# A change to a kernel

A Trainium2 kernel in Tile. Each change is traced through the code before it is run; then its result is given, and at the end why.

## The inputs

From the reference program:

~~~python
D_MODEL = 1024
BATCH = 1
SEQ = 1024
DEPTH = 2
EXPAND = 2
D_INNER = EXPAND * D_MODEL
N_MEM = 256
EPS = 1e-6
NEG = -1e30
BIG = 1e30
POOL_WINDOWS = (2, 4, 8, 16)
POOL_WIDTH = 3 * D_INNER // 8
POOL_GROUP = POOL_WIDTH // len(POOL_WINDOWS)
RET_HEADS = 4
RET_DK = 128
RET_DV = 192
RET_CHUNK = 128
ROPE_BASE = 10000.0
MEM_HEADS = 4
MEM_DH = 128
MEM_WIDTH = MEM_HEADS * MEM_DH
NSA_HEADS = 12
NSA_KV = 2
NSA_HPG = NSA_HEADS // NSA_KV
NSA_DH = 128
CMP_BLOCK = 32
CMP_STRIDE = 16
CMP_HIDDEN = 256
SLC_BLOCK = 64
SLC_TOPK = 8
WINDOW = 512
NSA_QBLOCK = 32
REL_BUCKETS = 32
REL_MAX_DIST = 128
EVEN_SPLITS = (POOL_WIDTH, RET_HEADS * RET_DK, RET_HEADS * RET_DK, RET_HEADS * RET_DV, MEM_WIDTH, D_INNER)
ODD_SPLITS = (NSA_HEADS * NSA_DH,) + (NSA_KV * NSA_DH,) * 6 + (3 * NSA_HEADS, MEM_WIDTH, D_INNER)
EVEN_COLS = sum(EVEN_SPLITS)
ODD_COLS = sum(ODD_SPLITS)
kernel_name = 'hybrid_pool_retention_nsa_memory'
_drawn_inputs = setup_inputs
def setup_inputs(seed: int = 0) -> dict:
    key = jax.random.key(seed)
    ks = jax.random.split(key, 20)
    n_even = (DEPTH + 1) // 2
    n_odd = DEPTH // 2
    def nrm(k, shape, scale):
        return scale * jax.random.normal(k, shape, jnp.float32)
    return {
        'x': nrm(ks[0], (BATCH, SEQ, D_MODEL), 1.0),
        'mem': nrm(ks[1], (BATCH, N_MEM, D_MODEL), 1.0),
        'norm_g': 1.0 + nrm(ks[2], (DEPTH, D_MODEL), 0.05),
        'final_g': 1.0 + nrm(ks[3], (D_MODEL,), 0.05),
        'mem_norm_g': 1.0 + nrm(ks[4], (D_MODEL,), 0.05),
        'rel_bias': nrm(ks[5], (REL_BUCKETS, NSA_HEADS), 0.5),
        'ev_w_in': nrm(ks[6], (n_even, D_MODEL, EVEN_COLS), D_MODEL ** -0.5),
        'ev_pool_w': nrm(ks[7], (n_even, len(POOL_WINDOWS), POOL_GROUP, POOL_GROUP), POOL_GROUP ** -0.5),
        'ev_pool_scale': 1.0 + nrm(ks[8], (n_even, POOL_WIDTH), 0.1),
        'ev_w_mem_kv': nrm(ks[9], (n_even, D_MODEL, 2 * MEM_WIDTH), D_MODEL ** -0.5),
        'ev_w_out': nrm(ks[10], (n_even, D_INNER, D_MODEL), D_INNER ** -0.5),
        'od_w_in': nrm(ks[11], (n_odd, D_MODEL, ODD_COLS), D_MODEL ** -0.5),
        'od_cmp_pe': nrm(ks[12], (n_odd, 2, CMP_BLOCK, NSA_DH), 0.1),
        'od_cmp_w1': nrm(ks[13], (n_odd, 2, CMP_BLOCK * NSA_DH, CMP_HIDDEN), (CMP_BLOCK * NSA_DH) ** -0.5),
        'od_cmp_b1': nrm(ks[14], (n_odd, 2, CMP_HIDDEN), 0.01),
        'od_cmp_w2': nrm(ks[15], (n_odd, 2, CMP_HIDDEN, NSA_DH), CMP_HIDDEN ** -0.5),
        'od_w_mem_kv': nrm(ks[16], (n_odd, D_MODEL, 2 * MEM_WIDTH), D_MODEL ** -0.5),
        'od_w_out': nrm(ks[17], (n_odd, D_INNER, D_MODEL), D_INNER ** -0.5),
    }
def setup_inputs(seed=0):
    import zlib
    import numpy as np
    out = dict(_drawn_inputs(seed))
    spreads = {}
    factors = {'mem_norm_g': 8.0, 'od_cmp_pe': 4.62, 'od_cmp_b1': 64.0, 'rel_bias': 5.909}
    for name, (base, spread) in spreads.items():
        noise = np.random.default_rng([zlib.crc32(name.encode()), seed]).standard_normal(out[name].shape)
        drawn = base * np.exp(spread * noise) if base else spread * noise
        out[name] = __import__('jax').numpy.asarray(drawn.astype(out[name].dtype))
    for name, factor in factors.items():
        out[name] = (out[name] * factor).astype(out[name].dtype)
    return out
~~~

## The kernel

This version passes the check below. Parts that the changes do not touch are left out, as marked.

~~~python
import math
from contextlib import ExitStack
import numpy as np
import concourse.bass as bass
import concourse.tile as tile
from concourse import mybir
F32 = mybir.dt.float32
F32R = mybir.dt.float32r
AF = mybir.ActivationFunctionType
OP = mybir.AluOpType
AX = mybir.AxisListType
PSUM = bass.MemoryType.PSUM
DRAM = bass.MemoryType.DRAM
D = 1024
T = 1024
HT = 512
NMEM = 256
EPS = 1e-6
NEG = -1e30
BIG = 1e30
LOW = -3e38
SCALE = 128.0 ** -0.5
RET_V = 192
NCMP = 63
# ... lines 25 to 31 stand in the diff
PW = 6
LOG_G = [math.log(1.0 - 2.0 ** (-5.0 - h)) for h in range(4)]
def net(tc, a, out, dbg=None):
    nc = tc.nc
    pe, act, dve, pool, sp = nc.tensor, nc.scalar, nc.vector, nc.gpsimd, nc.sync
    ctx = ExitStack()
    cst = ctx.enter_context(tc.tile_pool(name="cst", bufs=1))
    sm = ctx.enter_context(tc.tile_pool(name="sm", bufs=4))
    dr = ctx.enter_context(tc.tile_pool(name="dr", bufs=1, space=DRAM))
    tmp = ctx.enter_context(tc.tile_pool(name="tmp", bufs=1))
    cur = {}
    banks = {}
    def psum(name, **tags):
        old = cur.pop("cm", None)
        if old is not None:
            old.__exit__(None, None, None)
        cm = tc.tile_pool(name=name, bufs=1, space=PSUM, reuse_waits="tile")
# ... lines 49 to 52 left out
    def bank(tag, shape=(128, HT)):
        if tag not in banks:
            tag = ALIAS[tag]
        return cur["ps"].tile(list(shape), F32, name="ps_" + tag, tag=tag, bufs=banks[tag])
    def split(hi, lo, src, scale=None, eng=None):
# ... lines 58 to 71 left out
    def wraw(src, n=1024):
        r = cur["wp"].tile([128, cur["wn"]], F32, name="wr", tag="wr", bufs=cur["wr"])
        d = r[:, :n]
        sp.dma_start(d if len(src.shape) == 2 else d.rearrange("p (k m) -> p k m", k=src.shape[1]), src)
        return r
    def whl(src, eng=None):
        n = src.shape[-1]
        h = cur["wp"].tile([128, HT], F32R, name="wh", tag="wh", bufs=cur["wh"])
        l = cur["wp"].tile([128, HT], F32R, name="wl", tag="wl", bufs=cur["wh"])
        split(h[:, :n], l[:, :n], src, eng=eng)
        return h, l
    def wload(src, n=1024, eng=None):
        r = wraw(src, n)
        return [whl(r[:, i:min(n, i + HT)], eng) for i in range(0, n, HT)]
    def gemm(o, w, x, nk=8, c=128, start=True, stop=True, k0=0):
        for k in range(nk):
            e = (k0 + k) * c
            wh, wl = w[e // HT]
            e %= HT
            mm3(o, wh[:, e:e + c], wl[:, e:e + c], x[k][0], x[k][1],
                start and k == 0, stop and k == nk - 1)
    gains = cst.tile([128, 4, 8], F32, name="c_gains")
    sp.dma_start(gains, a["gains"])
    ones = cst.tile([128, 128], F32, name="ones")
# ... lines 96 to 99 left out
    def transpose(o, x, k=128):
        pe.transpose(o, x, ident[:k, :k])
    def add_square(acc, x, n, first, eng=None):
        if first:
            act.activation(acc, x, AF.Square)
        else:
            sq = tmp.tile([128, n], F32, name="sq", tag="uf", bufs=2)
            act.activation(sq, x, AF.Square)
            (eng or dve).tensor_tensor(acc, acc, sq, OP.add)
    def rstd_of(acc, n, keep=None):
        nt = n // 128
        ss = bank("t")
        for t in range(nt):
            pe.matmul(ss[:, t:t + 1], acc[:, t * 128:(t + 1) * 128], ones[:, 0:1], start=True, stop=True)
        return rstd_col(ss, nt, keep)
    def rstd_col(ss, nt, keep=None):
        rs = sm.tile([128, 4], F32, name="rs")
        dve.tensor_scalar(rs[:, :nt], ss[:, :nt], 1.0 / D, EPS, OP.mult, OP.add)
        rr = cst.tile([128, 4], F32, name="rrk" + keep) if keep else sm.tile([128, 4], F32, name="rr", bufs=2)
        pool.tensor_tensor(rr[:, :nt], rs[:, :nt], mhalf[:, :nt], OP.pow)
        return rr
    def spread(rr, n, raw=False, r=None):
        nt = n // 128
        rb = bank("t")
        dg = tmp.tile([128, nt, 128], F32, name="dg", tag="uf", bufs=2)
        for t in range(nt):
            dve.tensor_scalar(dg[:, t], ident, rr[:, t:t + 1], None, OP.mult)
            if raw:
                pe.matmul(rb[:, t * 128:(t + 1) * 128], ones, dg[:, t], start=True, stop=True)
        if raw:
            return rb
        pe.matmul(rb[:, :n], ones, dg.rearrange("p a b -> p (a b)"), start=True, stop=True)
        if r is None:
            r = cur["late"].tile([128, n], F32, name="rb", tag="rb")
        act.copy(r, rb[:, :n])
        return r
    def rstd_rows(acc, n, raw=False):
        rr = rstd_of(acc, n)
        return spread(rr, n, raw), rr
    U_ORDER = ("T3", "T1", "T2", "B22", "B21", "B11", "T4")
    def u_pool(uo, names=U_ORDER[:-1]):
        return {nm: [[uo.tile([128, HT], F32R, name=f"{nm}{k}{s}", tag=f"{nm}{k}{s}") for s in "hl"] for k in range(4)]
# ... lines 142 to 161 stand in the diff
                split(*U[("B11", "B21", "", "B22")[2 * f + k // 4]][k % 4], x[f][k])
    def u_sums(U, uo, x):
        for k in range(4):
            b11, b12, b22 = x[0][k], x[1][k], x[1][k + 4]
            dve.tensor_tensor(b11, b12, b11, OP.subtract)
            pool.tensor_tensor(b12, b22, b12, OP.subtract)
            dve.tensor_tensor(b22, b22, b11, OP.subtract)
            split(*U["T2"][k], b22)
        for k in range(4):
            split(*U["T3"][k], x[1][k], eng=(dve, pool)[k % 2])
        for k in range(4):
            split(*U["T1"][k], x[0][k], eng=(dve, pool)[k % 2])
        U["T4"] = u_late(uo)
        for k in range(4):
            pool.tensor_tensor(x[0][k + 4], x[0][k + 4], x[1][k + 4], OP.subtract)
            split(*U["T4"][k], x[0][k + 4])
    def product(o, w, x, start):
        for k in range(4):
# ... lines 180 to 186 stand in the diff
        S = [wp.tile([128, HT], F32, name=f"ws{i}", tag="ws", bufs=cur["ws"]) for i in range(4)]
        pool.tensor_tensor(S[0], rb[:, lo], rb[:, hi], OP.add)
# ... lines 189 to 197 stand in the diff
            return t
        def done(m, f, src, t):
            c = p_.tile([128, HT], F32, name="sc", tag="sc", bufs=cur["sc"])
            if scale == 1.0:
                dve.tensor_tensor(c, src, t, OP.add)
            else:
# ... lines 204 to 215 stand in the diff
        u3 = held(pa, "u3")
        pb = bank("b")
# ... lines 218 to 224 stand in the diff
            done(0, 1, pb, u2)
        pending.append(last)
    def flush():
# ... lines 228 to 238 stand in the diff
            x = r[:, (k % 4) * NMEM:(k % 4 + 1) * NMEM]
            s = slots[k // 2][k % 2]
            uh, ul = s[:, :NMEM], s[:, NMEM:]
            act.activation(uh, x, AF.Copy, scale=gains[:, 3, k:k + 1])
            dve.scalar_tensor_tensor(ul, x, gains[:, 3, k:k + 1], uh.bitcast(F32), OP.mult, OP.subtract)
            if first:
                add_square(acc, x, NMEM, k == 0)
# ... lines 246 to 251 stand in the diff
            gemm(o[:, :NMEM], w, u)
            if not memst:
                sp.dma_start(ident, a["ident"])
                memst["rr"] = rstd_of(acc, NMEM, "m")
                memst["rb"] = spread(memst["rr"], NMEM, r=cur["wp"].tile([128, NMEM], F32, name="mrb"))
# ... lines 257 to 262 stand in the diff
            for kk in range(2):
                k = 2 * c + kk
                for m in range(2):
                    mm3(o2[m], u[k][0][:, m * 128:(m + 1) * 128], u[k][1][:, m * 128:(m + 1) * 128],
                        w[kk][0], w[kk][1], k == 0, k == 7)
        for m in range(2):
# ... lines 269 to 275 stand in the diff
        t = p_.tile([128, 2, NMEM], F32, name="mkr", tag="xq", bufs=2)
        sp.dma_start(t[:, 0], kv[0][h])
        for m in range(2):
            sp.dma_start(t[:, 1, m * 128:(m + 1) * 128], kv[1][m][:, h * 128:(h + 1) * 128])
        split(mk[:, 0], mk[:, 1], t[:, 0])
        v = t[:, 1].rearrange("p (m d) -> p m d", m=2)
        split(mv[:, :, 0], mv[:, :, 1], v)
        return mk, mv
    def mem_att(x, mk, mv, p_, bufs=1, pbufs=2):
        qh = p_.tile([128, HT], F32R, name="xqh", tag="xqh", bufs=bufs)
        ql = p_.tile([128, HT], F32R, name="xql", tag="xql", bufs=bufs)
        split(qh, ql, x, SCALE)
        pr = p_.tile([128, 4, NMEM], F32, name="mp", tag="mp", bufs=bufs)
        for t2 in range(2):
            s = bank("s", (128, 2, NMEM))
# ... lines 291 to 293 left out
            mx = sm.tile([128, 2], F32, name="mmx")
# ... lines 295 to 315 left out
    def make_y(p_, src, s1, scal, tag=None, bufs=0):
        y = p_.tile([128, HT], F32, name="yf", tag=tag, bufs=bufs) if tag else s1
        dve.scalar_tensor_tensor(y, src, scal, s1, OP.mult, OP.mult)
        return y
    def split_y(p_, y, bufs, eng=None, tag="yhl"):
        yh = p_.tile([128, HT], F32R, name="yh", tag=tag, bufs=bufs)
        yl = p_.tile([128, HT], F32R, name="yl", tag=tag, bufs=bufs)
        split(yh, yl, y, eng=eng)
        return yh, yl
    def dram2(nm, n):
        return [[dr.tile([128, HT], F32, name=f"{nm}{k}_{f}") for f in range(2)] for k in range(n)]
    def fetch(p_, src, tag, bufs, name="zl"):
        t = p_.tile([128, HT], F32, name=name, tag=tag, bufs=bufs)
        sp.dma_start(t, src)
        return t
    def store(*dst):
        def sink(m, f, c, o, scale=1.0):
            if o is not None:
                act.activation(c, o, AF.Copy, scale=scale)
            sp.dma_start(dst[m][f], c)
        return sink
    def gate_sink(p_, *dst):
        def sink(m, f, c, o, scale=1.0):
            z = c if o is None else o
            th = p_.tile([128, HT], F32, name="th", tag="th", bufs=cur["th"])
            act.activation(th, z, AF.Tanh, scale=0.5)
# ... lines 342 to 348 stand in the diff
    cur["wp"] = wpx.enter_context(tc.tile_pool(name="wp", bufs=1, side="right"))
    cur.update(wn=1024, wr=2, wh=5, ws=4, hs=4, sc=3, th=1)
    psum("ps0", a=2, b=1, c=1, s=2, t=2)
    mkv = {}
# ... lines 353 to 454 stand in the diff
        sp.dma_start(corr, a["corr"])
        invw = pp.tile([128, 6], F32, name="c_invw")
        sp.dma_start(invw, a["invw"])
        psc = pp.tile([128, 6], F32, name="c_psc")
        sp.dma_start(psc, a["psc"])
        for hf in range(2):
            for p in range(2):
                pooled = []
                for j in range(3):
                    t = 3 * p + j
                    z = pp.tile([128, 16 + HT], F32, name="z", tag="z", bufs=2)
                    if hf == 0:
                        dve.memset(z[:, :16], 0.0)
                    else:
                        sp.dma_start(z[:, :16], zd["za"][t][0][:, HT - 16:])
                    sp.dma_start(z[:, 16:], zd["za"][t][hf])
                    w_of = {0: (1, 1), 1: (1, 2), 2: (2, 2), 3: (3, 3), 4: (3, 4), 5: (4, 4)}[t]
                    c = z
                    for lev in range(1, max(w_of) + 1):
                        nxt = pp.tile([128, 16 + HT], F32, name="sw", tag="sw", bufs=2)
                        d = 1 << (lev - 1)
                        lo = (2 << (lev - 1)) - 1
                        pool.tensor_tensor(nxt[:, lo:], c[:, lo:], c[:, lo - d:16 + HT - d], OP.add)
                        if lev > min(w_of):
                            pool.tensor_copy(nxt[0:64, 16:], c[0:64, 16:])
# ... lines 480 to 486 stand in the diff
                    split(ph, pl, pf)
                    pooled.append((ph, pl))
                w = wload(a["ev_pool"][p], 896)
                blk = 0
                for j in range(3):
                    f = 3 * p + j
                    ks = (0, 1) if j == 0 else (0, 1, 2) if j == 1 else (1, 2)
# ... lines 494 to 586 stand in the diff
        for ct in range(8):
            if ct == 0 and grp == 0:
                for m in range(4):
                    y = p_.tile([128, HT], F32, name="ymr", tag="ya", bufs=ya)
                    sp.dma_start(y, ymd[m][hf])
                    ys[12 + m] = y
            if ct == 0:
                yy = [split_y(p_, ys[f], 8) for f in order]
            w = wload(a["od_out"][grp, ct], 512, pool)
            o = bank("mm")
            gemm(o, w, yy, nk=4)
            xr = p_.tile([128, HT], F32, name="oxr", tag="xr", bufs=2)
            sp.dma_start(xr, (oacc[grp - 1] if grp else hd)[ct][hf])
            keep = grp == 3 and hf == 1
            t = p_.tile([128, HT], F32, name="oho", tag=f"Ps{ct % 4}" if keep else "ho", bufs=PB if keep else ho)
            dve.tensor_tensor(t, o, xr, OP.add)
            if grp < 3 or (ct < 4 and not keep):
                sp.dma_start(oacc[grp][ct][hf], t)
            if grp == 3:
                if ct == 0:
                    acc = cur["late"].tile([128, HT], F32, name="facc", tag="acc")
# ... lines 608 to 613 left out
        if grp == 3:
            rb, _ = rstd_rows(acc, HT, keep)
# ... lines 616 to 633 left out
    def rel_tables():
        with tc.tile_pool(name="rbp", bufs=1, reuse_waits="tile") as rbp:
# ... lines 636 to 655 left out
    def compress():
        with tc.tile_pool(name="cmpp", bufs=1, reuse_waits="tile") as cq:
# ... lines 658 to 708 left out
    def select():
        with tc.tile_pool(name="cp", bufs=1, reuse_waits="tile") as cp:
# ... lines 711 to 721 left out
            for g in range(2):
                imp = cp.tile([128, 8, 64], F32, name="imp", tag="imp", bufs=1)
                for hh in range(6):
# ... lines 725 to 727 left out
                    dst = bass.AP(tensor=B.tensor, offset=B.offset + 64, ap=[B.ap[0], [72, 7], [1, 15]])
# ... lines 729 to 736 left out
                    sc = cp.tile([128, 8, 64], F32, name="sc", tag="sc", bufs=1)
                    dve.tensor_tensor(sc, s, B, OP.add)
                    mx = sm.tile([128, 8], F32, name="cmx")
# ... lines 740 to 766 left out
                for i in range(4):
# ... lines 768 to 771 left out
                    dve.tensor_scalar(smask[g][:, i], s2, -2.9e38, NEG, OP.is_gt, OP.mult)
    def gates_in(p_):
        w = wload(a["od_gl"], 288)
        for f in range(2):
            o = bank("s")
            if f == 0:
                gemm(o[:36], w, U["B11"] + U["B21"], c=36)
            else:
                gemm(o[:36], w, U["B11"], nk=4, c=36, stop=False)
                gemm(o[:36], w, U["T1"], nk=4, c=36, start=False, stop=False)
                gemm(o[:36], w, U["B22"], nk=4, c=36, start=False, k0=4)
            gt = tmp.tile([36, HT], F32, name="gt", tag="uf", bufs=2)
            act.copy(gt, o[:36])
            b = bank("t", (128, 4, 36))
            for n in range(4):
                transpose(b[:, n], gt[:, n * 128:(n + 1) * 128], 36)
            act.activation(gts[:, 4 * f:4 * f + 4], b, AF.Tanh, scale=0.5)
# ... lines 789 to 809 stand in the diff
        for i in (12, 14):
            gate_pair(i)
        proj_pair("ks", 0)
        with tc.tile_pool(name="mx1", bufs=1, reuse_waits="tile") as mp_:
            g = mem_heads(mp_, "od", zo["xq"], sgd, ymd)
            for nm in ("kw", "vs", "vw", 0, 2, 4, 6, 8, 10):
                next(g, None)
                if isinstance(nm, str):
                    proj_pair(nm, 0)
                else:
                    gate_pair(nm)
            flush()
            drain(g)
    uox.close()
    wpx.close()
    psum("ps4", mm=2, s=2, t=3, o=1)
    kvp = ctx.enter_context(tc.tile_pool(name="kvp", bufs=1, reuse_waits="tile"))
    at0 = ctx.enter_context(tc.tile_pool(name="at0", bufs=1, reuse_waits="tile"))
# ... lines 828 to 832 left out
            KT[br, g] = [kvp.tile([128, T], F32R, name=f"k{br}{g}{x}") for x in "hl"]
            VN[br, g] = [kvp.tile([128, 8, 128], F32R, name=f"v{br}{g}{x}") for x in "hl"]
# ... lines 835 to 852 left out
    with ExitStack() as oc:
        at = oc.enter_context(tc.tile_pool(name="at", bufs=1, reuse_waits="tile"))
        cur["wp"] = oc.enter_context(tc.tile_pool(name="wp2", bufs=1, side="right", reuse_waits="tile"))
        cur.update(wn=512, wr=2, wh=2)
        def scores(hf, h, res):
# ... lines 858 to 860 left out
            src = frd[h]
# ... lines 862 to 989 left out
        ys = [{}, {}]
# ... lines 991 to 1001 left out
        for n, (hf, h) in enumerate(units):
# ... lines 1003 to 1070 left out
        cur = tp // 64
# ... lines 1072 to 1083 left out
    def cols(w, lo, n, width=128):
# ... lines 1085 to 1091 left out
    ev, od = g["ev_w_in"][0], g["od_w_in"][0]
    for nm, n in (("za", 6), ("q", 4), ("k", 4), ("v", 6), ("xq", 4), ("gate", 16)):
        a["ev_" + nm] = cols(ev, EV[nm], n)
    for nm, n in (("q", 12), ("kc", 2), ("vc", 2), ("ks", 2), ("vs", 2), ("kw", 2), ("vw", 2), ("xq", 4), ("gate", 16)):
        a["od_" + nm] = cols(od, OD[nm], n)
    a["od_gl"] = cols(od, OD["gl"], 1, 36)[0]
    for pre in ("ev", "od"):
# ... lines 1099 to 1115 left out
        for j, ks in enumerate(((0, 1), (0, 1, 2), (1, 2))):
# ... lines 1117 to 1140 left out
~~~

## The check

Each version is built for the chip and then run in the instruction-level simulator with its race detector on. The run must end, and the outputs must be finite and agree with the reference within bounds. A version can fail by a data race, a semaphore race, a deadlock, NaN or inf, wrong values, a read of memory that it has not written, or a refusal by the build. The simulator fills memory that was never written with NaN and refuses most reads of bytes that still belong to an earlier tile. Tile gives a tile its slot at its first write; tiles of one tag take their slots in the order in which the code first writes them, while other ready work may be reordered; a deadlock over slots is found when the kernel is built.

## Change 1, to the kernel above

~~~diff
--- before.py
+++ after.py
@@ -25,7 +25,7 @@
 POOL_WINDOWS = (2, 4, 8, 16)
 EV = dict(za=0, q=768, k=1280, v=1792, xq=2560, gate=3072)
 OD = dict(q=0, kc=1536, vc=1792, ks=2048, vs=2304, kw=2560, vw=2816, gl=3072, xq=3108, gate=3620)
-EV_ORDER = ((12, 13, 14, 15, 6, 7, 8, 9), (10, 11, 0, 1, 2, 3, 4, 5))
+EV_ORDER = ((12, 13, 14, 15, 0, 1, 2, 3), (4, 5, 6, 7, 8, 9, 10, 11))
 HO = 4
 ALIAS = dict(mm="s", o="s")
 PB = 2
@@ -142,20 +142,8 @@
                 for nm in names}
     def u_late(uo):
         return [[uo.tile([128, HT], F32R, name=f"T4{k}{s}", tag=f"T4{k}{s}") for s in "hl"] for k in range(4)]
-    def u_half(U, p_, x, src, gi, f, rr=None):
-        for k in range(8):
-            x[f][k] = p_.tile([128, HT], F32, name=f"x{f}{k}")
-            sp.dma_start(x[f][k], src[k])
-        if rr is None:
-            ss = bank("t")
-            for k in range(8):
-                sq = tmp.tile([128, HT], F32, name="sq", tag="uf", bufs=2)
-                act.activation(sq, x[f][k], AF.Square)
-                for t in range(4):
-                    pe.matmul(ss[:, t:t + 1], sq[:, t * 128:(t + 1) * 128], ones[:, 0:1],
-                              start=k == 0 and t == 0, stop=k == 7, skip_group_check=True)
-            rr = rstd_col(ss, 4)
-        rb = spread(rr, HT, r=p_.tile([128, HT], F32, name="rb", tag="rb", bufs=2))
+    def u_half(U, x, gi, f, rr, rb):
+        rb = spread(rr, HT, r=rb)
         for k in range(8):
             dve.scalar_tensor_tensor(x[f][k], x[f][k], gains[:, gi, k:k + 1], rb, OP.mult, OP.mult)
             if f == 0 or k >= 4:
@@ -180,7 +168,23 @@
             c = slice(k * 128, (k + 1) * 128)
             mm3(o, w[0][:, c], w[1][:, c], x[k][0], x[k][1], start and k == 0, k == 3, not start)
     pending = []
-    def strassen(U, sa, sb, sink, p_, scale=1.0):
+    def early(U, sa, sink, hold, out_t, scale=1.0):
+        ra = wraw(sa)
+        pa = bank("a")
+        product(pa, whl(ra[:, :HT], pool), U["B11"], True)
+        t = hold()
+        act.activation(t, pa, AF.Copy, scale=scale)
+        pc = bank("c")
+        product(pc, whl(ra[:, HT:], pool), U["B21"], True)
+        d = dr.tile([128, HT], F32, name=f"p1d{len(kept)}")
+        kept.append(d)
+        sp.dma_start(d, t)
+        c = out_t()
+        dve.scalar_tensor_tensor(c, pc, scale, t, OP.mult, OP.add)
+        sink(0, 0, c, None)
+        return d
+    kept = []
+    def strassen(U, sa, sb, sink, p_, scale=1.0, p1d=None):
         wp = cur["wp"]
         ra, rb = wraw(sa), wraw(sb)
         lo, hi = slice(0, HT), slice(HT, 1024)
@@ -189,9 +193,13 @@
         pool.tensor_tensor(S[1], S[0], ra[:, lo], OP.subtract)
         pool.tensor_tensor(S[2], ra[:, lo], rb[:, lo], OP.subtract)
         pool.tensor_tensor(S[3], ra[:, hi], S[1], OP.subtract)
+        def hold(nm):
+            return p_.tile([128, HT], F32, name=nm, tag="hs", bufs=cur["hs"])
         def held(src, nm):
-            t = p_.tile([128, HT], F32, name=nm, tag="hs", bufs=cur["hs"])
-            if scale == 1.0:
+            t = hold(nm)
+            if p1d is not None:
+                dve.scalar_tensor_tensor(t, src, scale, p1, OP.mult, OP.add)
+            elif scale == 1.0:
                 act.copy(t, src)
             else:
                 act.activation(t, src, AF.Copy, scale=scale)
@@ -204,12 +212,16 @@
                 dve.scalar_tensor_tensor(c, src, scale, t, OP.mult, OP.add)
             sink(m, f, c, None)
         pa = bank("a")
-        product(pa, whl(ra[:, lo]), U["B11"], True)
-        p1 = held(pa, "p1")
-        pc = bank("c")
-        product(pc, whl(ra[:, hi], pool), U["B21"], True)
-        done(0, 0, pc, p1)
-        product(pa, whl(S[1]), U["T2"], False)
+        if p1d is None:
+            product(pa, whl(ra[:, lo]), U["B11"], True)
+            p1 = held(pa, "p1")
+            pc = bank("c")
+            product(pc, whl(ra[:, hi], pool), U["B21"], True)
+            done(0, 0, pc, p1)
+        else:
+            p1 = hold("p1")
+            sp.dma_start(p1, p1d)
+        product(pa, whl(S[1]), U["T2"], p1d is not None)
         u2 = held(pa, "u2")
         flush()
         product(pa, whl(S[2]), U["T3"], False)
@@ -218,7 +230,10 @@
         product(pb, whl(S[0]), U["T1"], True)
         done(1, 1, pb, u3)
         product(pa, whl(rb[:, hi], pool), U["T4"], False)
-        sink(1, 0, p_.tile([128, HT], F32, name="sc", tag="sc", bufs=cur["sc"]), pa, scale)
+        if p1d is None:
+            sink(1, 0, p_.tile([128, HT], F32, name="sc", tag="sc", bufs=cur["sc"]), pa, scale)
+        else:
+            done(1, 0, pa, p1)
         s4 = whl(S[3])
         def last():
             product(pb, s4, U["B22"], False)
@@ -228,11 +243,9 @@
         while pending:
             pending.pop(0)()
     memst = {}
-    def mem_kv(pre, p_, slots):
+    def mem_kv(pre, acc, slots):
         u = []
         first = not memst
-        if first:
-            acc = p_.tile([128, NMEM], F32, name="macc")
         for k in range(8):
             if k % 4 == 0:
                 r = wraw(a["memT"][k:k + 4].rearrange("k p m -> p k m"))
@@ -246,6 +259,7 @@
             u.append((uh, ul))
         kd = [dr.tile([128, NMEM], F32, name=f"{pre}mkd{h}") for h in range(4)]
         vd = [dr.tile([128, HT], F32, name=f"{pre}mvd{m}") for m in range(2)]
+        mkv[pre] = kd, vd
         for h in range(4):
             w = wload(a[pre + "_mk"][h])
             o = bank("s")
@@ -257,6 +271,7 @@
             t = tmp.tile([128, HT], F32, name="mkx", tag="uf", bufs=2)
             dve.tensor_tensor(t[:, :NMEM], o[:, :NMEM], memst["rb"], OP.mult)
             sp.dma_start(kd[h], t[:, :NMEM])
+        yield
         o2 = [bank("s"), bank("s")]
         for c in range(4):
             w = wload(a[pre + "_mv"][c])
@@ -269,7 +284,7 @@
             t = tmp.tile([128, HT], F32, name="mvx", tag="uf", bufs=2)
             act.activation(t, o2[m], AF.Copy, scale=memst["rr"][:, m:m + 1])
             sp.dma_start(vd[m], t)
-        return kd, vd
+        yield
     def load_mkv(kv, h, p_, bufs):
         mk = p_.tile([128, 2, NMEM], F32R, name="mk", tag="mk", bufs=bufs)
         mv = p_.tile([128, 2, 2, 128], F32R, name="mv", tag="mv", bufs=bufs)
@@ -342,7 +357,6 @@
             dve.scalar_tensor_tensor(c, th, 1.0, z, OP.add, OP.mult)
             sp.dma_start(dst[m][f], c)
         return sink
-    hp_ = dram2("hp", 8)
     hd = dram2("hd", 8)
     zd = {nm: dram2("z" + nm, n) for nm, n in (("za", 6), ("q", 4), ("k", 4), ("v", 6), ("xq", 4), ("gate", 16))}
     wpx = ExitStack()
@@ -353,102 +367,107 @@
     yd = dram2("ye", 16)
     uox = ExitStack()
     uo = uox.enter_context(tc.tile_pool(name="uo0", bufs=1, side="right", reuse_waits="tile"))
-    with tc.tile_pool(name="up0", bufs=1, reuse_waits="tile") as p_:
-        U = u_pool(uo)
-        mkv["ev"] = mem_kv("ev", p_, u_late(uo))
-        x = [{}, {}]
-        for f in range(2):
-            u_half(U, p_, x, [a["xT"][k][:, f * HT:(f + 1) * HT] for k in range(8)], 0, f)
-        u_sums(U, uo, x)
-    def gate_of(p_, f, hf, tag="s1", bufs=1):
-        return fetch(p_, zd["gate"][f][hf], tag, bufs, "s1")
-    def keep_y(f, hf, y):
-        sp.dma_start(yd[f][hf], y)
+    stx = ExitStack()
+    st = stx.enter_context(tc.tile_pool(name="st0", bufs=1, reuse_waits="tile"))
+    mixd = dram2("mx", 16)
+    def wtile(nm):
+        return cur["wp"].tile([128, HT], F32, name=nm, tag="ws", bufs=cur["ws"])
     def mem_heads(p_, pre, xq, gate, dst, bufs=1, pbufs=1):
         for h in range(4):
             mk, mv = load_mkv(mkv[pre], h, p_, 1)
             for f in range(2):
                 o = mem_att(fetch(p_, xq[h][f], "xq", 2), mk, mv, p_, bufs, pbufs)
-                s1 = fetch(p_, gate[12 + h][f], "xq", 2, "s1")
-                sp.dma_start(dst[h][f], make_y(p_, o, s1, 0.5))
+                if gate is None:
+                    y = p_.tile([128, HT], F32, name="mo", tag="xq", bufs=2)
+                    act.copy(y, o)
+                else:
+                    y = make_y(p_, o, fetch(p_, gate[12 + h][f], "xq", 2, "s1"), 0.5)
+                sp.dma_start(dst[h][f], y)
                 yield
     def retention(rp):
+        def slot(i, shape=(128, HT), nm=None):
+            return rp.tile(list(shape), F32, name=nm or f"rt{i}", tag=f"f{i}")
         rv = rp.tile([128, 8], F32, name="c_rv")
         sp.dma_start(rv, a["rv"])
         for p in range(2):
             retm = rp.tile([128, 2, 128], F32, name="retm", tag="retm")
             sp.dma_start(retm, a["retm"][:, 2 * p:2 * p + 2])
-            R = [None] * 2
+            R = [slot(9 + hh, (128, 2, RET_V), f"R{hh}") for hh in range(2)]
+            nr = [0, 0]
             for hf in range(2):
-                rope = rp.tile([128, 2, HT], F32, name="rope", tag="rope")
-                sp.dma_start(rope, a["rope"][:, :, hf * HT:(hf + 1) * HT])
-                vn = rp.tile([128, 4, 384], F32, name="vn", tag="vn")
+                rope = [slot(j, nm="rope") for j in range(2)]
+                for j in range(2):
+                    sp.dma_start(rope[j], a["rope"][:, j, hf * HT:(hf + 1) * HT])
+                vn = rp.tile([128, 4, 384], F32, name="vn", tag="g0")
                 for j in range(3):
-                    vt = fetch(rp, zd["v"][3 * p + j][hf], "rA", 2)
+                    vt = slot(2 + j % 2, nm="vt")
+                    sp.dma_start(vt, zd["v"][3 * p + j][hf])
                     b = bank("t", (128, 4, 128))
                     for n in range(4):
                         transpose(b[:, n], vt[:, n * 128:(n + 1) * 128])
                     act.copy(vn[:, :, j * 128:(j + 1) * 128], b)
-                rns = [rp.tile([128, 384], F32, name=f"rn{n}", tag=f"rn{n}") for n in range(4)]
+                rn = rp.tile([128, 4, 384], F32, name="rn", tag="g1")
                 yield
                 for hh in range(2):
                     h = 2 * p + hh
                     rots = []
                     for nm in ("q", "k"):
-                        A = fetch(rp, zd[nm][h][hf], "rA", 2)
-                        B = rp.tile([128, HT], F32, name="rB", tag="rB", bufs=1)
-                        r = rp.tile([128, HT], F32, name="rot" + nm, tag="rot" + nm, bufs=1)
-                        dve.tensor_tensor(r, A, rope[:, 0], OP.mult)
-                        dve.tensor_tensor(B[0:64], A[64:128], rope[64:128, 1], OP.mult)
-                        dve.tensor_tensor(B[64:128], A[0:64], rope[0:64, 1], OP.mult)
+                        A = slot(2 + (nm == "k"), nm="rA")
+                        sp.dma_start(A, zd[nm][h][hf])
+                        B = slot(4, nm="rB")
+                        r = slot(5 + (nm == "k"), nm="rot" + nm)
+                        dve.tensor_tensor(r, A, rope[0], OP.mult)
+                        dve.tensor_tensor(B[0:64], A[64:128], rope[1][64:128], OP.mult)
+                        dve.tensor_tensor(B[64:128], A[0:64], rope[1][0:64], OP.mult)
                         pool.tensor_tensor(r, r, B, OP.add)
                         rots.append(r)
                     qT, kT = rots
                     b = bank("t", (128, 4, 128))
                     for n in range(4):
                         transpose(b[:, n], kT[:, n * 128:(n + 1) * 128])
-                    kn = rp.tile([128, 4, 128], F32, name="kn", tag="kn")
+                    kn = slot(7, (128, 4, 128), "kn")
                     act.activation(kn, b, AF.Copy, scale=rv[:, h:h + 1])
                     b = bank("s", (128, 4, 128))
                     for n in range(4):
                         c = slice(n * 128, (n + 1) * 128)
                         pe.matmul(b[:, n], kT[:, c], qT[:, c], start=True, stop=True)
-                    am = rp.tile([128, 4, 128], F32, name="am", tag="am")
+                    am = slot(8, (128, 4, 128), "am")
                     dve.tensor_tensor(am, b, retm[:, hh][:, None, :].to_broadcast([128, 4, 128]), OP.mult)
                     vs_ = slice(hh * RET_V, (hh + 1) * RET_V)
                     for n in range(4):
                         o = bank("s")
                         c = slice(n * 128, (n + 1) * 128)
-                        pe.matmul(o[:, :RET_V], am[:, n], vn[:, n, vs_], start=True, stop=R[hh] is None)
-                        if R[hh] is not None:
-                            pe.matmul(o[:, :RET_V], qT[:, c], R[hh], start=False, stop=True)
+                        old = R[hh][:, nr[hh] % 2]
+                        pe.matmul(o[:, :RET_V], am[:, n], vn[:, n, vs_], start=True, stop=nr[hh] == 0)
+                        if nr[hh]:
+                            pe.matmul(o[:, :RET_V], qT[:, c], old, start=False, stop=True)
                         if not (hf == 1 and n == 3):
                             kv = bank("t")
                             pe.matmul(kv[:, :RET_V], kn[:, n], vn[:, n, vs_], start=True, stop=True)
-                            Rn = rp.tile([128, RET_V], F32, name=f"R{hh}", tag=f"R{hh}", bufs=2)
-                            if R[hh] is None:
+                            nr[hh] += 1
+                            Rn = R[hh][:, nr[hh] % 2]
+                            if nr[hh] == 1:
                                 act.copy(Rn, kv[:, :RET_V])
                             else:
-                                dve.scalar_tensor_tensor(Rn, R[hh], math.exp(LOG_G[h] * 128), kv[:, :RET_V],
+                                dve.scalar_tensor_tensor(Rn, old, math.exp(LOG_G[h] * 128), kv[:, :RET_V],
                                                          OP.mult, OP.add)
-                            R[hh] = Rn
-                        st = sm.tile([128, 6], F32, name="st")
+                        st_ = sm.tile([128, 6], F32, name="st")
                         ag = sm.tile([128, 2], F32, name="ag")
-                        dve.bn_stats(st, o[:, :RET_V])
-                        dve.bn_aggr(ag, st)
+                        dve.bn_stats(st_, o[:, :RET_V])
+                        dve.bn_aggr(ag, st_)
                         vv = sm.tile([128, 1], F32, name="vv")
                         dve.tensor_tensor(vv, ag[:, 1:2], rv[:, 4 + h:5 + h], OP.add)
                         rr = sm.tile([128, 1], F32, name="lr")
                         pool.tensor_tensor(rr, vv, mhalf[:, :1], OP.pow)
-                        dve.tensor_scalar(rns[n][:, vs_], o[:, :RET_V], ag[:, 0:1], rr, OP.subtract, OP.mult)
+                        dve.tensor_scalar(rn[:, n, vs_], o[:, :RET_V], ag[:, 0:1], rr, OP.subtract, OP.mult)
                     yield
                 for j in range(3):
-                    f = 6 + 3 * p + j
-                    s1 = gate_of(rp, f, hf, "rA", 2)
                     b = bank("t")
                     for n in range(4):
-                        transpose(b[:, n * 128:(n + 1) * 128], rns[n][:, j * 128:(j + 1) * 128])
-                    keep_y(f, hf, make_y(rp, b, s1, 0.5))
+                        transpose(b[:, n * 128:(n + 1) * 128], rn[:, n, j * 128:(j + 1) * 128])
+                    t = slot(2 + j % 2, nm="ro")
+                    act.copy(t, b)
+                    sp.dma_start(mixd[6 + 3 * p + j][hf], t)
                 yield
     def pooling(pp):
         corr = pp.tile([128, 6, 16], F32, name="c_corr")
@@ -480,7 +499,7 @@
                         c = nxt
                     if hf == 0:
                         dve.tensor_tensor(c[:, 16:32], c[:, 16:32], corr[:, t], OP.mult)
-                    pf = tmp.tile([128, HT], F32, name="pf", tag="uf", bufs=2)
+                    pf = pp.tile([128, HT], F32, name="pf", tag="pf", bufs=1)
                     dve.scalar_tensor_tensor(pf, c[:, 16:], invw[:, t:t + 1], z[:, 16:], OP.mult, OP.subtract)
                     ph = pp.tile([128, HT], F32R, name="pfh", tag="pfh", bufs=3)
                     pl = pp.tile([128, HT], F32R, name="pfl", tag="pfl", bufs=3)
@@ -494,93 +513,165 @@
                     o = bank("s")
                     gemm(o, w, [pooled[k] for k in ks], nk=len(ks), k0=blk)
                     blk += len(ks)
-                    pa = pp.tile([128, HT], F32, name="pa", tag="pa", bufs=1)
+                    pa = pp.tile([128, HT], F32, name="pa", tag="pa", bufs=2)
                     act.activation(pa, o, AF.Copy, scale=psc[:, f:f + 1])
-                    keep_y(f, hf, make_y(pp, pa, gate_of(pp, f, hf), 0.5))
+                    sp.dma_start(mixd[f][hf], pa)
                 yield
     def drain(g):
         for _ in g:
             pass
-    with tc.tile_pool(name="st0", bufs=1, reuse_waits="tile") as p_:
-        def ev_pair(nm, i):
-            sa, sb = a["ev_" + nm][i], a["ev_" + nm][i + 1]
-            d0, d1 = zd[nm][i], zd[nm][i + 1]
-            strassen(U, sa, sb, gate_sink(p_, d0, d1) if nm == "gate" else store(d0, d1), p_)
-        for nm, i in (("xq", 0), ("xq", 2), ("gate", 12), ("gate", 14), ("v", 0)):
+    def mix_sink(i):
+        def sink(m, f, c, o, scale=1.0):
+            z = c if o is None else o
+            th = st.tile([128, HT], F32, name="th", tag="th", bufs=cur["th"])
+            act.activation(th, z, AF.Tanh, scale=0.5)
+            dve.scalar_tensor_tensor(c, th, 1.0, z, OP.add, OP.mult)
+            dve.scalar_tensor_tensor(c, c, 0.5, fetch(tmp, mixd[i + m][f], "uf", 2, "mix"), OP.mult, OP.mult)
+            sp.dma_start(yd[i + m][f], c)
+        return sink
+    def ev_pair(nm, i, p1d=None):
+        strassen(U, a["ev_" + nm][i], a["ev_" + nm][i + 1],
+                 mix_sink(i) if nm == "gate" else store(zd[nm][i], zd[nm][i + 1]), st, p1d=p1d)
+    ahead = [("xq", 0), ("xq", 2), ("za", 0), ("za", 2), ("za", 4), ("v", 0)]
+    kd = {}
+    with tc.tile_pool(name="up0", bufs=1, reuse_waits="tile") as p_:
+        U = u_pool(uo)
+        mem = mem_kv("ev", wtile("macc")[:, :NMEM], u_late(uo))
+        next(mem)
+        x = [{}, {}]
+        for f in range(2):
+            acc = wtile("xacc")
+            for k in range(8):
+                x[f][k] = p_.tile([128, HT], F32, name=f"x{f}{k}")
+                sp.dma_start(x[f][k], a["xT"][k][:, f * HT:(f + 1) * HT])
+                add_square(acc, x[f][k], HT, k == 0, (dve, pool)[f])
+            u_half(U, x, 0, f, rstd_of(acc, HT), wtile("rb"))
+            if f == 0:
+                drain(mem)
+                for nm, i in ahead:
+                    kd[nm, i] = early(U, a["ev_" + nm][i], store(zd[nm][i], zd[nm][i + 1]),
+                                      lambda: st.tile([128, HT], F32, name="p1", tag="hs", bufs=cur["hs"]),
+                                      lambda: st.tile([128, HT], F32, name="sc", tag="sc", bufs=cur["sc"]))
+        u_sums(U, uo, x)
+    for nm, i in ahead[:2]:
+        ev_pair(nm, i, kd[nm, i])
+    with tc.tile_pool(name="mx0", bufs=1, reuse_waits="tile") as mp_:
+        flush_at = ahead[2:]
+        g = mem_heads(mp_, "ev", zd["xq"], None, mixd[12:])
+        for n, (nm, i) in enumerate(flush_at):
+            ev_pair(nm, i, kd[nm, i])
+            next(g)
+            next(g)
+        drain(g)
+    with tc.tile_pool(name="pp", bufs=1, reuse_waits="tile") as pp:
+        g = pooling(pp)
+        for nm, i in (("v", 2), ("v", 4), ("q", 0), ("k", 0)):
             ev_pair(nm, i)
-        with tc.tile_pool(name="mx0", bufs=1, reuse_waits="tile") as mp_:
-            g = mem_heads(mp_, "ev", zd["xq"], zd["gate"], [yd[12 + h] for h in range(4)])
-            for nm, i in (("v", 2), ("v", 4), ("q", 0), ("k", 0), ("gate", 6), ("gate", 8)):
-                next(g, None)
-                ev_pair(nm, i)
-            drain(g)
-        ev_pair("q", 2)
-        with tc.tile_pool(name="rp0", bufs=1, reuse_waits="tile") as rp:
-            g = retention(rp)
-            next(g, None)
-            for nm, i in (("k", 2), ("gate", 10), ("za", 0), ("za", 2), ("za", 4), ("gate", 0), ("gate", 2), ("gate", 4)):
-                next(g, None)
-                ev_pair(nm, i)
-                next(g, None)
-            flush()
-            drain(g)
+            next(g)
+        drain(g)
+    fxx = ExitStack()
+    fx = fxx.enter_context(tc.tile_pool(name="fx", bufs=1, reuse_waits="tile"))
+    g = retention(fx)
+    for nm, i in (("q", 2), ("k", 2), ("gate", 0), ("gate", 2), ("gate", 4), ("gate", 12), ("gate", 14)):
+        ev_pair(nm, i)
+        next(g)
+        next(g)
+    drain(g)
+    def halves(t):
+        return [t[:, j] for j in range(3)]
+    def y_in(hl, src):
+        h, l = hl
+        sp.dma_start(l.bitcast(F32), src)
+        act.copy(h, l.bitcast(F32))
+        dve.tensor_tensor(l, l.bitcast(F32), h.bitcast(F32), OP.subtract)
+        return hl
+    ev_pair("gate", 6)
+    cells = [fx.tile([128, HT], F32R, name=f"yA{i}", tag=f"f{i}") for i in range(10)]
+    cells += halves(fx.tile([128, 3, HT], F32R, name="yA10", tag="g0"))
+    cells += halves(fx.tile([128, 3, HT], F32R, name="yA13", tag="g1"))
+    yA0 = [y_in((cells[2 * k], cells[2 * k + 1]), yd[EV_ORDER[0][k]][0]) for k in range(8)]
+    ev_pair("gate", 8)
+    ev_pair("gate", 10)
+    flush()
     uox.close()
+    uox = ExitStack()
+    uo = uox.enter_context(tc.tile_pool(name="uoA", bufs=1, side="right", reuse_waits="tile"))
+    U = u_pool(uo, ("B11", "B21"))
+    tags = ["hs"] * 4 + ["sc"] * 3 + ["th"]
+    X = [[st.tile([128, HT], F32, name=f"h0{k}", tag=tags[k], bufs=cur[tags[k]]) for k in range(8)], None]
     rh = []
-    upx = ExitStack()
-    up = upx.enter_context(tc.tile_pool(name="up1", bufs=1, reuse_waits="tile"))
-    X = [{}, {}]
-    with ExitStack() as ec:
-        ep = ec.enter_context(tc.tile_pool(name="ep", bufs=1, reuse_waits="tile"))
-        def out_tile(ct, hf, w, ys, first):
-            o = bank("a")
-            gemm(o, w, ys)
-            xr = fetch(ep, a["xT"][ct][:, hf * HT:(hf + 1) * HT] if first else hp_[ct][hf], "xr", 2, "xr")
-            dve.tensor_tensor(xr, o, xr, OP.add)
-            sp.dma_start((hp_ if first else hd)[ct][hf], xr)
-            return xr
-        with tc.tile_pool(name="g0", bufs=1, side="right", reuse_waits="tile") as gp:
-            with tc.tile_pool(name="pp", bufs=1, side="right", reuse_waits="tile") as pp:
-                g = pooling(pp)
-                ys = [[split_y(gp, fetch(tmp, yd[f][hf], "uf", 2, "yr"), 32) for f in EV_ORDER[0]] for hf in range(2)]
-                for ct in range(8):
-                    w = wload(a["ev_out"][0, ct])
-                    for hf in range(2):
-                        out_tile(ct, hf, w, ys[hf], True)
-                    if ct % 2 == 0:
-                        next(g, None)
-                drain(g)
-        uox = ExitStack()
-        uo = uox.enter_context(tc.tile_pool(name="uoA", bufs=1, side="right", reuse_waits="tile"))
-        U = u_pool(uo, ("B11", "B21"))
+    with tc.tile_pool(name="yq", bufs=1, side="right", reuse_waits="tile") as yq:
+        def y_group(grp, hf, tag):
+            return [y_in([yq.tile([128, HT], F32R, name=f"y{x}", tag=f"{tag}{k}{x}") for x in "hl"],
+                         yd[EV_ORDER[grp][k]][hf]) for k in range(8)]
+        def y_out(ct, hf, o, acc):
+            x = X[hf][ct]
+            dve.tensor_tensor(x, o, x, OP.add)
+            sp.dma_start(hd[ct][hf], x)
+            sq = tmp.tile([128, HT], F32, name="sq", tag="uf", bufs=2)
+            if ct == 0:
+                act.activation(acc, x, AF.Square)
+            else:
+                act.activation(sq, x, AF.Square)
+                pool.tensor_tensor(acc, acc, sq, OP.add)
+        yB = y_group(1, 0, "B")
+        yA1 = None
         for hf in range(2):
-            ys = [split_y(ep, fetch(tmp, yd[f][hf], "uf", 2, "yr"), 16) for f in EV_ORDER[1]]
-            acc = ep.tile([128, HT], F32, name="hacc", tag="hacc", bufs=1)
+            if hf:
+                X[1] = [fx.tile([128, HT], F32, name=f"h1{k}", tag=f"f{k}") for k in range(8)]
+                yB = y_group(1, 1, "B")
+            ys = [yA1 if hf else yA0, yB]
+            acc = wtile("hacc")
             for ct in range(8):
-                t = out_tile(ct, hf, wload(a["ev_out"][1, ct]), ys, False)
-                add_square(acc, t, HT, ct == 0, pool)
+                sp.dma_start(X[hf][ct], a["xT"][ct][:, hf * HT:(hf + 1) * HT])
+            o = {}
+            for grp in range(2):
+                for ct in range(4):
+                    if grp == 0:
+                        o[ct] = bank("aabc"[ct])
+                    gemm(o[ct], wload(a["ev_out"][grp, ct]), ys[grp], start=grp == 0, stop=grp == 1)
+                    if grp:
+                        y_out(ct, hf, o[ct], acc)
+            for ct in range(4, 8):
+                o = bank("aabc"[ct - 4])
+                for grp in range(2):
+                    gemm(o, wload(a["ev_out"][grp, ct]), ys[grp], start=grp == 0, stop=grp == 1)
+                y_out(ct, hf, o, acc)
+                if not hf and ct == 5:
+                    yA1 = y_group(0, 1, "A")
             rh.append(rstd_of(acc, HT, str(hf)))
             if hf == 0:
-                u_half(U, up, X, [hd[k][0] for k in range(8)], 1, 0, rh[0])
+                u_half(U, X, 1, 0, rh[0], wtile("rb"))
     uo = uox.enter_context(tc.tile_pool(name="uo1", bufs=1, side="right", reuse_waits="tile"))
     U.update(u_pool(uo, ("T3", "T1", "T2", "B22")))
-    mkv["od"] = mem_kv("od", None, u_late(uo))
-    u_half(U, up, X, [hd[k][1] for k in range(8)], 1, 1, rh[1])
+    drain(mem_kv("od", None, u_late(uo)))
+    qd = dram2("qd", 12)
+    zo = {nm: dram2("o" + nm, n)
+          for nm, n in (("kc", 2), ("vc", 2), ("ks", 2), ("vs", 2), ("kw", 2), ("vw", 2), ("xq", 4))}
+    def od_dst(nm, i):
+        d = qd if nm == "q" else zo[nm]
+        return store(d[i], d[i + 1]), SCALE if nm == "q" else 1.0
+    ahead = [("kc", 0), ("vc", 0), ("q", 0), ("q", 2), ("q", 4), ("q", 6)]
+    for n, (nm, i) in enumerate(ahead):
+        sink, sc_ = od_dst(nm, i)
+        kd[nm, i] = early(U, a["od_" + nm][i], sink,
+                          lambda: fx.tile([128, HT], F32, name="p1", tag=f"f{8 + n % 2}"),
+                          lambda: fx.tile([128, HT], F32, name="sc", tag=("f10", "g0", "g1")[n % 3]), sc_)
+    u_half(U, X, 1, 1, rh[1], wtile("rb"))
     u_sums(U, uo, X)
-    upx.close()
+    fxx.close()
+    stx.close()
     kvs = ctx.enter_context(tc.tile_pool(name="kvs", bufs=1, reuse_waits="tile"))
     gts = kvs.tile([128, 8, 36], F32, name="gts")
     kcT = kvs.tile([128, 2, 64], F32, name="kcmpT")
     vc = [[kvs.tile([64, 128], F32R, name=f"vc{g}{x}") for x in "hl"] for g in range(2)]
     smask = [kvs.tile([128, 4, 16], F32, name=f"smask{g}") for g in range(2)]
     Gs = kvs.tile([128, 15, 12], F32, name="Gs")
-    qd = dram2("qd", 12)
     sgd = dram2("sgd", 16)
     pcd = [[dr.tile([128, 256], F32, name=f"pcd{h}_{f}") for f in range(2)] for h in range(12)]
     ymd = dram2("ymd", 4)
     oacc = [dram2(f"oa{x}_", 8) for x in range(4)]
     frd = dr.tile([12, 128, 383], F32, name="frd")
-    zo = {nm: dram2("o" + nm, n)
-          for nm, n in (("kc", 2), ("vc", 2), ("ks", 2), ("vs", 2), ("kw", 2), ("vw", 2), ("xq", 4))}
     def od_out(p_, hf, ys, grp, order, ho=HO, ya=5):
         hs = []
         yy = []
@@ -789,21 +880,21 @@
             dve.tensor_scalar(gts[:, 4 * f:4 * f + 4], gts[:, 4 * f:4 * f + 4], 0.5, 0.5, OP.mult, OP.add)
     cur.update(hs=4, sc=3, th=1)
     with tc.tile_pool(name="st1", bufs=1, reuse_waits="tile") as p_:
-        def proj_pair(nm, i, scale=1.0):
-            d = qd if nm == "q" else zo[nm]
-            strassen(U, a["od_" + nm][i], a["od_" + nm][i + 1], store(d[i], d[i + 1]), p_, scale)
+        def proj_pair(nm, i):
+            sink, sc_ = od_dst(nm, i)
+            strassen(U, a["od_" + nm][i], a["od_" + nm][i + 1], sink, p_, sc_, kd.get((nm, i)))
         def gate_pair(i):
             strassen(U, a["od_gate"][i], a["od_gate"][i + 1], gate_sink(p_, sgd[i], sgd[i + 1]), p_)
         proj_pair("kc", 0)
         proj_pair("vc", 0)
-        proj_pair("q", 0, SCALE)
+        proj_pair("q", 0)
         rel_tables()
-        proj_pair("q", 2, SCALE)
+        proj_pair("q", 2)
         compress()
-        proj_pair("q", 4, SCALE)
+        proj_pair("q", 4)
         gates_in(p_)
         for i in (6, 8, 10):
-            proj_pair("q", i, SCALE)
+            proj_pair("q", i)
         proj_pair("xq", 0)
         select()
         proj_pair("xq", 2)
~~~

### Trace

1. Hunks in diff order.
 - `EV_ORDER` is permuted.
 - `u_half` loses its loads and its norm, and takes `rr, rb`.
 - `early` is new: banks "a" and "c", a DRAM tile `p1d{n}`, caller-chosen SBUF tiles, sink block (0,0).
 - `strassen` gains `p1d`: it skips the first two products, reloads `p1`, and adds it in `held` and in `done(1, 0, pa, p1)`.
 - `mem_kv` becomes a generator and sets `mkv[pre]` itself.
 - `hp_` goes. `mixd`, `wtile` (tag "ws") and pool `st` appear.
 - `mem_heads` accepts `gate is None`.
 - `retention` moves to tags f0 to f10, g0 and g1; `pooling` writes `mixd`.
 - `mix_sink`, `ev_pair`, the dict `kd` and two `ahead` lists are new.
 - Output projection: `y_in`, `yq`, banks "aabc", `X` in tags of `st` and `fx`.
 - `od_dst`, with `qd` and `zo` made earlier; `proj_pair` passes `kd.get((nm, i))`.

2. `u_half` and `early`, first half. For f=0, index `2 * f + k // 4` gives B11 for k 0..3 and B21 for k 4..7. `early` needs exactly those two, and it runs after `u_half` of f=0. It puts scale·A11·B11 in `t`, saves it to `d`, forms `c` = scale·pc + t, and calls `sink(0, 0, c, None)`. With `store`, that writes block (0,0). Sound.

3. Algebra in `strassen` with `p1d`. `product(pa, whl(S[1]), U["T2"], p1d is not None)` starts a fresh group, so `pa` lacks P1. `held` gives scale·pa + p1 for u2 and u3, and `done(1, 0, pa, p1)` does so for block (1,0). `p1` was already scaled by `early`. Block (1,1) comes from `done(1, 1, pb, u3)` and block (0,1) from `last`. Block (0,0) is written only in the branch `if p1d is None:`. So every pair given a `p1d` relies on `early` having run with that pair's own destination. This is to be checked per caller.

4. Slots. "hs" has 4: p1, u2, u3, then the next p1. The next u2 takes a slot that is free by then: u3's, free after `done(1, 1, pb, u3)`, or the first p1's, free after `done(1, 0, pa, p1)`. The u2 kept by `pending` is consumed at `flush()`. In "ws" the order is macc, xacc, rb, xacc, rb; the fifth takes macc's slot, whose last reader is `rstd_of(acc, NMEM, "m")` inside `next(mem)`. No cycle.

5. Deferred block (0,1). Could a generator read DRAM before `last` has written it? `mem_heads` starts after `ev_pair("za", 0)`, which flushes xq 2. `pooling` starts after v 2, with za 4 flushed by v 0. `retention` starts after q 2, which flushes k 0; p=1 first reads q and k in the gate 4 trip, after k 2 was flushed by gate 0. Gate 6 to 11 read `mixd[6..11]` after `drain(g)`. Yields are 8, 4 and 16 against 8, 4 and 14 `next` calls, so no StopIteration. All close.

6. `retention` slots. A for q and k are f2 and f3, and B reuses f4 after `pool.tensor_tensor(r, r, B, OP.add)`. R has two halves chosen by `nr[hh] % 2`: trip one writes half 1, trip two reads half 1 and writes half 0, and the last trip (hf=1, n=3) writes none. With `nr[hh] == 0` the `old` matmul is skipped, so nothing unwritten is read.

7. Space in the fx phase, in bytes. fx: 11×2048 + 2×6144 + 1024 + 32 = 35872. st: 16384. uo: 56×2048 = 114688. wp: 8192 + 20480 + 8192 + 1024 = 37888. tmp: 4096. The sum is 208928. The Trainium skill's SBUF page leaves about 208 KiB, so about 3900 remain for cst and sm. The printed ones are small: ones and ident 512 each, gains 128, columns of 32. The removed `rp0` set was 34848, so growth is 1024. Some cst and sm lines are left out, so the total cannot be fully formed; nothing printed overruns.

8. Output projection. `"aabc"` opens four banks, each in its own tile, with `start=grp == 0, stop=grp == 1`; the PSUM page of the Trainium skill clears bits per bank, so separate banks do not disturb each other. `yA0` reads `[0]` halves of yd 12..15 and 0..3, all written by then. `yB` reads yd 4..11 after the final `flush()`. X[1] takes f0..f7 after the hf=0 gemms on `yA0`. The host line packing `ev_out` is left out; it must follow `EV_ORDER`.

9. `y_in` operands: the DMA moves F32 to a bitcast view, then act writes `h` and dve writes `l` as F32R last. Legal, no PSUM for pool or DMA.

10. Callers with `p1d`. The first `ahead` holds ("xq", 0), ("xq", 2), ("za", 0), ("za", 2), ("za", 4), ("v", 0), each stored as `kd[nm, i] = early(...)` with `a["ev_" + nm]` and `zd`. Each is later used by `ev_pair(nm, i, kd[nm, i])`. Consistent.

11. The second `ahead` holds ("kc", 0), ("vc", 0), ("q", 0), ("q", 2), ("q", 4), ("q", 6), and writes into the same `kd`. Is `kd` emptied between? The only net-level `kd = {}` stands before `up0`; the `kd` in `mem_kv` is local. So the even-layer keys survive.

12. `proj_pair` does `kd.get((nm, i))`. For q 8, q 10, ks, vs, kw and vw there is no key, so None and the full product. For `proj_pair("xq", 0)` the key ("xq", 0) exists: it is the even layer's DRAM tile. Likewise `proj_pair("xq", 2)`. Both take the `else` branch: `sp.dma_start(p1, p1d)` loads an even-layer product, and block (0,0) is skipped.

13. Consequence. The sink is `store(zo["xq"][0], zo["xq"][1])`. Blocks (1,1), (1,0) and (0,1) are written with a wrong p1. `zo["xq"][0][0]` and `zo["xq"][2][0]` are separate DRAM tiles from `dram2`, and no instruction writes them, because the odd `ahead` has no xq. Then `mem_heads(mp_, "od", zo["xq"], sgd, ymd)` does `fetch(p_, xq[h][f], "xq", 2)` with h=0, f=0: its first trip reads a tile that was never written.

14. Weighing. The missing write is certain on every schedule, and the read of `zo["xq"][0][0]` is the first use of the damaged data. The wrong values in the other blocks come with it but show only at the output; NaN would follow from the same unwritten bytes. The forecast is a failure by a read of never-written memory, in the odd layer's memory attention.

Verdict before the run: it reads memory that it has not written, or goes out of bounds (chance of passing: 3 in 100).

### Result

The version produced NaN or inf.

~~~text
NonfiniteError: oxq0_0_7642 has 65536 nan elements, 100%
~~~

## Trying a fix

Steps 12 and 13 found it: `oxq0_0` is `zo["xq"][0][0]`, and 65536 elements are its whole 128 by 512, never written. The same slip leaves `zo["xq"][2][0]` unwritten. The odd layer must start with a `kd` that holds no even-layer keys.

~~~diff
--- before.py
+++ after.py
@@ -652,4 +652,5 @@
         d = qd if nm == "q" else zo[nm]
         return store(d[i], d[i + 1]), SCALE if nm == "q" else 1.0
+    kd = {}
     ahead = [("kc", 0), ("vc", 0), ("q", 0), ("q", 2), ("q", 4), ("q", 6)]
     for n, (nm, i) in enumerate(ahead):
~~~

With an empty `kd`, both xq pairs get None, compute their own P1 and write all four blocks, while the six odd pairs made by `early` keep their keys. No even pair reads `kd` afterwards. The patch adds no tile; two pairs gain the two products and slots of the ordinary path, which ks and kw already use. The remaining risk is a fault in the reused slots, the space total or the left-out packing of `ev_out`. Chance of passing: 85 in 100.

The patched version passed the check.

The pass confirms that a fresh `kd` lets both odd xq pairs write all four blocks; the patched version was not run on a chip. The patch cures the fault and gives up nothing: the six odd pairs of `early` keep their saved products. A dict of another name for the odd layer, filled by its `ahead` loop and read in `proj_pair`, would mend it as well.

## Why change 1 failed

The rule that decides comes from the code: a lookup that hits skips the store to block (0,0), so each key that can hit needs an `early` call that wrote that block under the same destination. Before the change `strassen` had no `p1d`, and every pair computed its own P1 and stored block (0,0) itself.

A chip would be harmed: stale DRAM would be read for (0,0), and the other three blocks would use a wrong `p1`. Not run.

The trace in hindsight. The forecast was right about the failure and its place, but the kind it named, a read of unwritten memory, came out as NaN or inf. Steps 11 to 13 decided it, and they hold. Step 1 is wrong to call `ev_pair` new: the kernel before the change had `def ev_pair(nm, i):` inside its `st0` block, and the change moves it out and gives it `p1d` and `mix_sink`. Nothing in the forecast rests on that. The checker reported the unwritten tile as NaN, the course step 14 allowed: "NaN would follow from the same unwritten bytes".

Recounted, and they hold: 208928 bytes in step 7, yields 8, 4 and 16 in step 5.

The patched version's pass settles the open space doubt of step 7, whose cst and sm lines were left out, and the `ev_out` packing of step 8, also left out. The second harm, named in step 13, a wrong `p1` in the other three blocks of each odd-layer xq pair, comes from the same lookup; the patched version does not have it.

To carry over. When a change caches partial results in a dict keyed by name and index, and a later layer reuses those names, check that no key left by the earlier layer can hit in the later one; a fresh dict per layer is one way. Where a cache hit skips a store, find the writer of that block for every key that can hit.
